# A change to a kernel

A Trainium2 kernel in raw Bass. Each change is traced through the code before it is run; then its result is given, and at the end why.

## The inputs

From the reference program:

~~~python
D_MODEL = 1024
BATCH = 1
SEQ = 256
DEPTH = 1
NORM_EPS = 1e-6
L2_EPS = 1e-6
ROPE_THETA = 500000.0
NEG_INF = -1e30
GDN_HEADS = 8
GDN_DK = 128
GDN_DV = 128
GDN_CONV = 4
GDN_CHUNK = 64
NSA_HEADS = 8
NSA_GROUPS = 2
NSA_REP = NSA_HEADS // NSA_GROUPS
NSA_DK = 128
NSA_DV = 128
ROT_DIM = NSA_DK // 4
CMP_LEN = 32
CMP_STRIDE = 16
SEL_LEN = 64
SEL_TOPK = 16
WINDOW = 512
Q_BLOCK = 128
SEL_FORCE = 1e4
MEM_LEN = 256
XATTN_HEADS = 4
XATTN_DH = 128
N_EXPERTS = 32
TOP_K = 4
D_EXPERT = D_MODEL
SWIGLU_LIMIT = 7.0
SWIGLU_ALPHA = 1.702
MOE_BLOCK = 256
IN_WIDTHS = (
    GDN_HEADS * GDN_DK,
    GDN_HEADS * GDN_DK,
    GDN_HEADS * GDN_DV,
    GDN_HEADS * GDN_DV,
    GDN_HEADS,
    GDN_HEADS,
    NSA_HEADS * NSA_DK,
    NSA_GROUPS * NSA_DK,
    NSA_GROUPS * NSA_DV,
    NSA_GROUPS * NSA_DK,
    NSA_GROUPS * NSA_DV,
    NSA_GROUPS * NSA_DK,
    NSA_GROUPS * NSA_DV,
    NSA_HEADS * 3,
    D_MODEL,
    D_MODEL,
)
D_IN = sum(IN_WIDTHS)
~~~

The reference program's inputs, by name, type and shape:

~~~text
x: float32 [1, 256, 1024]
mem: float32 [1, 256, 1024]
attn_norm_g: float32 [1, 1024]
w_in: float32 [1, 1024, 8744]
gdn_conv_w: float32 [1, 4, 3072]
gdn_a_log: float32 [1, 8]
gdn_dt_bias: float32 [1, 8]
gdn_norm_g: float32 [1, 128]
cmp_pe_k: float32 [1, 32, 128]
cmp_w1_k: float32 [1, 4096, 128]
cmp_w2_k: float32 [1, 128, 128]
cmp_pe_v: float32 [1, 32, 128]
cmp_w1_v: float32 [1, 4096, 128]
cmp_w2_v: float32 [1, 128, 128]
w_branch_a: float32 [1, 1024, 1024]
w_branch_b: float32 [1, 1024, 1024]
w_mix_out: float32 [1, 1024, 1024]
xattn_norm_g: float32 [1, 1024]
mem_norm_g: float32 [1, 1024]
xattn_w_q: float32 [1, 1024, 512]
xattn_w_kv: float32 [1, 1024, 1024]
xattn_w_o: float32 [1, 512, 1024]
ffn_norm_g: float32 [1, 1024]
router_w: float32 [1, 1024, 32]
router_b: float32 [1, 32]
w_gate_up: float32 [1, 32, 1024, 2048]
b_gate_up: float32 [1, 32, 2048]
w_down: float32 [1, 32, 1024, 1024]
b_down: float32 [1, 32, 1024]
final_norm_g: float32 [1024]
~~~

## The kernel

This version passes the check below. Parts that the changes do not touch are left out, as marked.

~~~python
import math
import numpy as np
import concourse.bass as bass
from concourse import mybir
from contextlib import ExitStack
P = 128
D = 1024
KT = D // P
SEQ = 256
TT = SEQ // P
HEADS = 8
GROUPS = 2
REP = HEADS // GROUPS
DH = 128
CONV = 4
ROT = 32
CMP_LEN, CMP_STRIDE = 32, 16
NCMP = (SEQ - CMP_LEN) // CMP_STRIDE + 1
XH = 4
NE = 32
TOPK = 4
# ... lines 22 to 29 left out
C_KC = C_NQ + D
KV = GROUPS * DH
C_VC, C_KS, C_VS, C_KW, C_VW = (C_KC + KV * i for i in range(1, 6))
C_NG = C_KC + 6 * KV
C_MA = C_NG + 3 * HEADS
C_MB = C_MA + D
K_ID, K_TRIU, K_STRICT, K_ONES, K_ZERO, K_CAUSAL, K_IOTA, K_CMPA = (P * i for i in range(8))
K_CMPM = K_CMPA + TT * NCMP
K_E = K_CMPM + TT * NCMP
K_SEL = K_E + NE
K_EPS = K_SEL + NE
NK = K_EPS + 1
R_ROT, R_COS, R_SIN = 0, ROT, ROT + SEQ
NR = ROT + 2 * SEQ
SLOT = 256
RING = 4
# ... lines 46 to 76 left out
def build(nc, a, dbg=None):
    f32, bf16, i32 = mybir.dt.float32, mybir.dt.bfloat16, mybir.dt.int32
    ALU, ACT, AX = mybir.AluOpType, mybir.ActivationFunctionType, mybir.AxisListType
    def cols(w, c0, k=KT, n=SLOT):
        return w[:, c0:c0 + n].rearrange("(k p) n -> p k n", p=P)
    w_in = a["w_in"]
    chunks = [cols(w_in, c) for c in range(0, 4 * D, SLOT)]
    chunks += [cols(w_in, C_NQ + c) for c in range(0, D, SLOT)]
    chunks += [cols(w_in, c) for c in (C_KC, C_VC, C_KS, C_KW)]
    chunks += [cols(w_in, C_MA + c) for c in range(0, D, SLOT)]
# ... lines 87 to 99 stand in the diff
    chunks += [cols(a["w_branch_b"], c) for c in range(0, D, SLOT)]
    N_MIX = len(chunks)
    chunks += [cols(a["w_mix_out"], c) for c in range(0, D, SLOT)]
    N_XQ = len(chunks)
    chunks += [cols(a["xattn_w_q"], c) for c in range(0, XH * DH, SLOT)]
    N_XO = len(chunks)
# ... lines 106 to 112 stand in the diff
    start_goal = [first_goal[1] + 50 * b + 2 for b in range(HEADS // 2)]
# ... lines 114 to 120 stand in the diff
    step_goal = [[ct_goal[-1] + 9 * i + 5, ct_goal[-1] + 9 * i + 9] for i in range(8)]
    all_goal = PRODUCTS * len(fillers)
    ctx = ExitStack()
    with ctx:
# ... lines 125 to 143 left out
        X = sb("X", [P, TT, D])
        hT = sb("hT", [P, KT, SEQ])
        C = sb("C", [P, NK])
        R = sb("R", [ROT, NR])
        ring = sb("ring", [P, RING, KT * SLOT])
# ... lines 149 to 155 left out
        w_rt = sb("w_rt", [P, KT, NE])
        TK = sb("TK", [P, 4, TT, HEADS])
        gates = sb("gates", [P, TT, 3 * HEADS])
        stat = sb("stat", [P, 5, 3, TT])
# ... lines 160 to 169 left out
        rowsA, rowsB, memx, Xn = E(P), E(P), E(TT, D), E(TT, D)
        mT = E(KT, SEQ)
# ... lines 172 to 199 left out
        vtok = E(2, TT, KV)
        blk = E(2, CMP_LEN, GROUPS * NCMP)
        S = [E(REP, SEQ) for _ in range(2)]
# ... lines 203 to 207 left out
        s1, s1g = E(2, GROUPS * NCMP), E(2, GROUPS * NCMP)
# ... lines 209 to 212 left out
        yaT, mixT = big[:, 8:16, :], big[:, 16:24, :]
        def tiles(i, *dims):
            v = big[:, i:i + 8, :].rearrange("p a b -> p (a b)")
            return v.rearrange("p (a b) -> p a b", b=dims[-1]) if len(dims) == 2 else v.rearrange("p (a b c) -> p a b c", b=dims[1], c=dims[2])
        x2n = tiles(0, TT, D)
# ... lines 218 to 226 stand in the diff
        blk_ok w1_act w2_mm w2_ok qcopy rope_mm rope_ok
        sc_mm sc_read mx_ok ex_ok pn_ok tp_mm tp_taken cs_mm cs_max cs_exp cs_ok ct_mm ct_ok pv_mm pv_ok
        zsig z_ok mb_ok mixed
        lg_mm lg_sub lg_exp lg_ok rk_mm pass_ok prep_ok
# ... lines 231 to 233 left out
        ring_in = [sem(f"ring_in{i}") for i in range(RING)]
        gu_in = [sem(f"gu_in{k}") for k in range(KT)]
        dn_in = [sem(f"dn_in{k}") for k in range(KT)]
        psum = ctx.enter_context(nc.psum_tensor("psum", [P, 8 * 512], f32))
        PB = [psum[:, 512 * i:512 * (i + 1)] for i in range(8)]
# ... lines 239 to 241 left out
        ones = C[:, K_ONES:K_ONES + P]
        eps = C[:, K_EPS:K_EPS + 1]
        one = C[:, K_ONES:K_ONES + 1]
        def gain(n):
            return colsA[:, CONV * 24 + 8 * n:CONV * 24 + 8 * n + 8]
# ... lines 247 to 251 left out
        x3n = M(TT, D)
# ... lines 253 to 265 left out
        fgb = rflat[:, 0:D]
        bselv = bselb.bitcast(bf16)
        rb = small[0:1, 0:NE]
        mbf = mb[:, :, :].rearrange("p a b -> p (a b)")
        at["rt"] = 0
        def RT(*dims):
# ... lines 272 to 281 stand in the diff
        wd = early[:, KT * 2 * D:EXPERT].rearrange("p (k n) -> p k n", k=KT)
        def sparse_step(i):
            g, br, t = i // 4, i // 2 % 2, i % 2
            return dict(q=lambda h: qr[:, g * REP + h, t * P:(t + 1) * P], k=lambda h: big[:, 20 + 2 * br + g, :],
                        n=t + 1, S=S[i % 2], PT=PT[br], t=t, gate=gates[:, t, :].rearrange("p (h b) -> p h b", b=3)[:, g * REP:(g + 1) * REP, 1 + br:2 + br])
        def memory_step(t):
            return dict(q=lambda h: xqT[:, h, t * P:(t + 1) * P], k=lambda h: xkT[:, h, :], n=TT, S=S2[t], PT=PTx, t=t, gate=None)
        steps = [sparse_step(i) for i in range(8)] + [memory_step(t) for t in range(TT)]
        smx, ssum = small[:, 64:72].rearrange("p (a b) -> p a b", a=2), small[:, 72:80].rearrange("p (a b) -> p a b", a=2)
        scope = dict(locals())
# ... lines 292 to 298 stand in the diff
                if n >= RING:
                    sp.wait_ge(s["proj_done"], n - RING + 1)
                k = src.shape[1]
                dst = ring[:, n % RING, 0:k * src.shape[2]].rearrange("p (k n) -> p k n", k=k)
                sp.dma_start(dst, src).then_inc(ring_in[n % RING], 16)
# ... lines 304 to 310 stand in the diff
                    sp.dma_start(w_rt[:, :, :], a["router_w"].rearrange("(k p) n -> p k n", p=P)).then_inc(s["rt_in"], 16)
                    sp.dma_start(rb, a["router_b"]).then_inc(s["rt_in"], 16)
            sp.wait_ge(s["pv_ok"], 4)
            sp.wait_ge(s["prep_ok"], 1)
            sp.wait_ge(s["mixed"], 4)
            for k in range(KT):
                sp.dma_start(wg[:, k, :], a["w_gate_up"][0, k * P:(k + 1) * P, :]).then_inc(gu_in[k], 16)
            for k in range(KT):
                sp.dma_start(wd[:, k, :], a["w_down"][0, k * P:(k + 1) * P, :]).then_inc(dn_in[k], 16)
            sp.wait_ge(s["proj_done"], N_END)
            sp.dma_start(fgb, a["final_norm_g"].rearrange("(o d) -> o d", o=1).to_broadcast([P, D])).then_inc(s["fg_in"], 16)
            def expert(n, e):
                for k in range(KT):
                    sp.wait_ge(s["gu_used"], n * KT + (k + 1 - KT))
                    sp.dma_start(wg[:, k, :], a["w_gate_up"][bass.ds(e, 1), k * P:(k + 1) * P, :].rearrange("o p n -> (o p) n")).then_inc(gu_in[k], 16)
                for k in range(KT):
                    sp.wait_ge(s["dn_used"], n * KT + (k + 1 - KT))
                    sp.dma_start(wd[:, k, :], a["w_down"][bass.ds(e, 1), k * P:(k + 1) * P, :].rearrange("o p n -> (o p) n")).then_inc(dn_in[k], 16)
            with sp.Fori(1, NE) as e:
                expert(e, e)
            sp.wait_ge(s["pass_ok"], 1)
            many = sp.value_load(npass[0:1, 0:1], min_val=0, max_val=SEQ)
            with sp.If(many > CAP):
# ... lines 334 to 347 stand in the diff
                return pe.matmul(out, lhsT, rhs, start=start, stop=stop)
            def tr(out, in_):
# ... lines 350 to 361 stand in the diff
            tr(PB[0][:, 0:P], rowsA)
            tr(PB[0][:, P:P + 65], rowsB[0:65, :]).then_inc(s["cols_tr"], 1)
            norm_T(0)
            pe.wait_ge(s["wba_in"], 32)
            pe.wait_ge(s["hT_n"], 4)
# ... lines 367 to 372 left out
            last.then_inc(s["ba_mm"], 1)
            def chunk(slot, nth, turn, src, tok=False, tiles=2, half=None, kt=KT):
                bank = PB[slot % 2]
                if half in (None, 0):
                    pe.wait_ge(ring_in[slot], nth)
                    pe.wait_ge(s["proj_taken"], turn)
# ... lines 379 to 387 left out
                if half in (None, 1):
                    last.then_inc(s["proj_done"], 1)
            def chunk_n(n, src, **kw):
                chunk(n % RING, 16 * (n // RING + 1), n + 1, src, **kw)
# ... lines 392 to 395 left out
            pe.wait_ge(s["tp_ok"], 1)
            pe.wait_ge(s["hT_n"], 8)
# ... lines 398 to 400 left out
            last.then_inc(s["tp_tr"], 1)
            filled = [0]
            def fill(goal):
                goal = min(goal, all_goal)
                for j in range(filled[0], goal):
                    n, i, k = fillers[j // PRODUCTS], j // KT % 2, j % KT
                    if (i, k) == (0, 0):
                        pe.wait_ge(ring_in[n % RING], 16 * (n // RING + 1))
                        pe.wait_ge(s["proj_taken"], n + 1)
                        if n == N_BA:
                            pe.wait_ge(s["z_ok"], 1)
                    out = PB[n % 2][:, i * SEQ:(i + 1) * SEQ]
                    src = mT if N_XKV <= n < N_VS else oaT if n >= N_BA else hT
                    if N_XKV + 2 <= n < N_VS:
                        last = mm(out, src[:, k, i * P:(i + 1) * P], rw(n % RING)[:, k, :], k == 0, k == KT - 1)
                    else:
                        last = mm(out, rw(n % RING)[:, k, i * P:(i + 1) * P], src[:, k, :], k == 0, k == KT - 1)
                    if (i, k) == (1, KT - 1):
                        last.then_inc(s["proj_done"], 1)
                filled[0] = max(filled[0], goal)
# ... lines 421 to 451 left out
            def after(b, part):
# ... lines 453 to 483 left out
                else:
                    pe.wait_ge(s["sqo_ok"], b + 1)
                    mm(PB[7], ones, flat2(sqo)).then_inc(s["so_mm"], 1)
# ... lines 487 to 495 left out
            for b in range(HEADS // 2):
# ... lines 497 to 503 left out
                for lv in range(1, LEVELS):
# ... lines 505 to 520 left out
                    fill(gap_goal[b][2 * lv - 1])
            for part in range(5):
# ... lines 523 to 542 stand in the diff
            mm(PB[4][:, 0:GROUPS * NCMP], w2[:, 0, :], s1[:, 0, :])
            for g in range(GROUPS):
                last = mm(PB[4][0:NCMP, 64 + g * DH:64 + (g + 1) * DH], s1[:, 1, g * NCMP:(g + 1) * NCMP], w2[:, 1, :])
            last.then_inc(s["w2_mm"], 1)
            fill(w2_goal)
            pe.wait_ge(s["rope_in"], 16)
            for r in range(6):
                if r >= 2:
                    pe.wait_ge(s["rope_ok"], r - 1)
                src = big[0:ROT, 8 + 2 * r:10 + 2 * r, :] if r < 4 else big[0:ROT, 20 + 2 * (r - 4):22 + 2 * (r - 4), :]
                mm(PB[2 + r % 2][0:ROT, :], R[:, R_ROT:R_ROT + ROT], src.rearrange("p a b -> p (a b)")).then_inc(s["rope_mm"], 1)
# ... lines 554 to 593 left out
            for g in range(GROUPS):
# ... lines 595 to 602 left out
                for h in range(REP):
                    o = PB[6 + h // 2][:, (h % 2) * SEQ:(h % 2 + 1) * SEQ]
                    mm(o, vc[:, g, :], PcT[:, g * REP + h, :], True, False)
                    for br in range(2):
                        mm(o, vtok[:, br, 0, g * DH:(g + 1) * DH], PT[br][:, 0, h, :], False, False)
# ... lines 608 to 621 stand in the diff
            pe.wait_ge(s["proj_taken"], N_XO + 2)
            scores(8)
# ... lines 624 to 627 left out
            for h in range(XH):
                o = PB[h // 2][:, (h % 2) * SEQ:(h % 2 + 1) * SEQ]
                for kt in range(TT):
                    last = mm(o, xv[:, kt, h * DH:(h + 1) * DH], PTx[:, kt, h, :], kt == 0, kt == 1)
# ... lines 632 to 653 stand in the diff
                    for tt in range(TT):
                        last = mm(PB[4 + k // 4][:, (k % 4) * P:(k % 4 + 1) * P], x3n[:, tt, k * P:(k + 1) * P], Pg[:, tt, :, :].rearrange("p a b -> p (a b)"), tt == 0, tt == 1)
# ... lines 656 to 713 left out
                    experts(t)
        @block.scalar
# ... lines 716 to 734 stand in the diff
            act.preload_act_table_set("natural_log_exp_and_others")
            act.wait_ge(s["sp_lin"], 1)
            fn(g1[:, 2, :], g1[:, 1, :], ACT.Exp, scale=-1.0)
            fn(abias[:, 2:3], abias[:, 0:1], ACT.Exp)
            act.drain()
            fn(g1[:, 3, :], g1[:, 2, :], ACT.Ln, bias=one[0:HEADS, :]).then_inc(s["sp_exp"], 1)
            act.wait_ge(s["gc_ok"], 1)
            fn(TP[:, 2, :], g1[:, 0, :], ACT.Exp)
            fn(g1[:, 2, :], GB[:, 0, :], ACT.Exp).then_inc(s["gc_exp"], 1)
            for h in range(HEADS):
                act.dma_start(GBrow[:, h, :], GB[h:h + 1, :, :].rearrange("p a b -> p (a b)")).then_inc(s["gbrow_in"], 16)
            act.wait_ge(s["pads"], 1)
            act.preload_act_table(ACT.Sigmoid)
            with act.Fori(0, 3) as it:
                for j in range(RING):
                    act.wait_ge(s["proj_done"], 4 * it + (j + 1))
                    act.wait_ge(s["conv_ok"], 4 * it + (j + 1))
                    fn(raw[:, j % 2, :, CONV - 1:], PB[j % 2].rearrange("p (a b) -> p a b", b=SEQ)).then_inc(s["proj_taken"], 1)
                    act.wait_ge(s["conv_ok"], 4 * it + (j + 3))
                    fn(csg[:, j % 2, :], cy[:, j % 2, :], ACT.Sigmoid).then_inc(s["sig_ok"], 1)
# ... lines 755 to 761 stand in the diff
                    n = fillers[drained[0]]
                    act.wait_ge(s["proj_done"], n + 1)
                    if n < N_XKV:
                        i = 2 * (n - N_Z)
                        fn(flat2(big[:, i:i + 2, :]), PB[n % 2]).then_inc(s["proj_taken"], 1)
                    elif n < N_XKV + 2:
                        act.wait_ge(s["qd_ok"], 4)
                        i = 2 * (n - N_XKV)
                        fn(flat2(xkT[:, i:i + 2, :]), PB[n % 2]).then_inc(s["proj_taken"], 1)
                    elif n < N_VS:
# ... lines 772 to 778 stand in the diff
                        fn(flat2(yaT[:, i:i + 2, :]), PB[n % 2]).then_inc(s["proj_taken"], 1)
                    drained[0] += 1
            for i in range(HEADS):
# ... lines 782 to 785 left out
                act.drain()
                fn(lnr[i % 2], lnr[i % 2], ACT.Exp, scale=-0.5).then_inc(s["rinv_g"], 1)
                act.wait_ge(s["dd_ok"], i + 1)
                fn(EDm[:, i, :, :], ddh[i % 2], ACT.Exp)
                fn(eG[:, i, :], PB[2 + i % 2][:, P:SEQ], ACT.Exp).then_inc(s["ed_ok"], 1)
                out(table_goal[i])
            def after(b, part):
# ... lines 793 to 798 left out
                elif part == 3:
                    act.wait_ge(s["o_mm"], b + 1)
                    fn(flat2(sqo), PB[5], ACT.Square).then_inc(s["sqo_ok"], 1)
                elif part == 4:
                    act.wait_ge(s["so_mm"], b + 1)
                    fn(flat2(lno), PB[7], ACT.Ln, scale=1.0 / DH, bias=eps)
                    act.drain()
                    fn(lno, lno, ACT.Exp, scale=-0.5).then_inc(s["lno_ok"], 1)
# ... lines 807 to 822 left out
                out(tail_goal[part])
            out(delta_goal)
# ... lines 825 to 837 stand in the diff
            fn(vc, PB[4][0:NCMP, 64:64 + KV].rearrange("p (a b) -> p a b", b=DH)).then_inc(s["w2_ok"], 1)
            out(cs_goal)
            act.wait_ge(s["cs_max"], 1)
            fn(sc, sc, ACT.Exp).then_inc(s["cs_exp"], 1)
            for r in range(4):
                act.wait_ge(s["ct_mm"], r + 1)
                fn(PcT[:, 2 * r:2 * r + 2, :].rearrange("p a b -> p (a b)"), PB[6 + r % 2][0:NCMP, :]).then_inc(s["ct_ok"], 1)
# ... lines 845 to 870 left out
            out(all_goal)
            act.preload_act_table(ACT.Sigmoid)
# ... lines 873 to 879 stand in the diff
                fn(xqT[:, i:i + 2, :].rearrange("p a b -> p (a b)"), PB[n % 2]).then_inc(s["proj_taken"], 1)
            exps(8)
            exps(9)
            turned(8)
            turned(9)
            for h in range(0, XH, 2):
# ... lines 886 to 892 stand in the diff
                act.wait_ge(s["pgt_mm"], t + 1)
                fn(PGT.rearrange("p a b c -> p (a b c)"), PB[2]).then_inc(s["pgt_ok"], 1)
                for e in range(2):
                    act.wait_ge(s["act_g"], 2 * t + (e + 1))
                    fn(sg, gg, ACT.Sigmoid, scale=ALPHA).then_inc(s["act_s"], 1)
# ... lines 898 to 905 left out
            many = act.value_load(npass[0:1, 0:1], min_val=0, max_val=SEQ)
            with act.If(many > CAP):
# ... lines 908 to 914 stand in the diff
            def tt(out, a0, a1, op):
                return dve.tensor_tensor(out, a0, a1, op)
            def ts(out, a0, s1, op, s2=None, op2=None):
                return dve.tensor_scalar(out, a0, s1, s2, op) if op2 is None else dve.tensor_scalar(out, a0, s1, s2, op, op2)
            def stt(out, a0, sc_, a1, op, op2):
                return dve.scalar_tensor_tensor(out, a0, sc_, a1, op, op2)
            def bc(v, n):
# ... lines 922 to 942 stand in the diff
            dr()
            stt(g1[:, 1, :], g1[:, 0, :], -1.0, g1[:, 0, :], ALU.mult, ALU.max).then_inc(s["sp_lin"], 1)
            dve.wait_ge(s["sp_exp"], 1)
            stt(g1[:, 2, :], g1[:, 0, :], 0.0, g1[:, 3, :], ALU.max, ALU.add)
# ... lines 947 to 957 left out
            dve.tensor_copy(TP[:, 1, :], GB[:, 0, :]).then_inc(s["gc_ok"], 1)
            dve.wait_ge(s["gc_exp"], 1)
            tt(TP[:, 3, :], g1[:, 2, :], GB[:, 1, :], ALU.mult).then_inc(s["tp_ok"], 1)
            dve.sem_inc(s["conv_ok"], 2)
            with dve.Fori(0, 3) as it:
                for j in range(RING):
                    dve.wait_ge(s["proj_taken"], 4 * it + (j + 3))
                    dve.wait_ge(s["mul_ok"], 4 * it + (j + 1))
                    for tap in range(CONV):
                        for i in range(2):
# ... lines 968 to 970 left out
                            last = ts(y, x, w, ALU.mult) if tap == 0 else stt(y, x, w, y, ALU.mult, ALU.add)
                        if tap < CONV - 1:
# ... lines 973 to 980 stand in the diff
            for i in range(HEADS):
                dve.wait_ge(s["bc_mm"], i + 1)
# ... lines 983 to 989 left out
                if i < 4:
                    stt(f, f, SCALE, flat2(lnr[i % 2]), ALU.mult, ALU.mult).then_inc(s["qk_ok"], 1)
# ... lines 992 to 997 left out
            def before(b, part):
# ... lines 999 to 1018 left out
                elif part == 3:
                    dr()
                    tt(Um[B], mid(ident, 4), dd, ALU.subtract).then_inc(s["u0_ok"], 1)
                elif part == 4:
                    tt(qd[B], cT[:, e, P:SEQ], eG[:, e, :], ALU.mult).then_inc(s["qd_ok"], 1)
            def after(b, part):
# ... lines 1025 to 1027 left out
                elif part == 2:
                    dve.wait_ge(s["ws_mm"], b + 1)
                    tt(vn, u[:, 1:4:2, :], PB[6][:, 0:SEQ].rearrange("p (a b) -> p a b", b=P), ALU.subtract).then_inc(s["vn_ok"], 1)
# ... lines 1031 to 1036 left out
            for b in range(HEADS // 2):
                B = b % 2
                for lv in range(1, LEVELS):
                    for half in range(2):
                        gap = 2 * lv - 2 + half
                        if half:
# ... lines 1043 to 1045 left out
                            tt(flat2(Um[B]), flat2(Um[B]), PB[4], ALU.subtract).then_inc(s["tu_ok"], 1)
# ... lines 1047 to 1052 left out
            dve.wait_ge(s["proj_taken"], N_XKV + 2)
            for v in range(2):
                for g in range(GROUPS):
                    win = big[:, 16 + 2 * v + g, :].rearrange("p (m b) -> p b m", b=CMP_STRIDE)
                    for half in range(2):
                        l = slice(half * CMP_STRIDE, (half + 1) * CMP_STRIDE)
                        pe_cols = colsB[:, CMP_LEN * v + half * CMP_STRIDE:CMP_LEN * v + (half + 1) * CMP_STRIDE]
                        last = tt(blk[:, v, l, g * NCMP:(g + 1) * NCMP], win[:, :, half:half + NCMP], bc(pe_cols, NCMP), ALU.add)
                last.then_inc(s["blk_ok"], 1)
            dve.wait_ge(s["zsig"], 1)
            tt(zs, zs, big[:, 0:8, :], ALU.mult)
# ... lines 1064 to 1070 stand in the diff
            cos, sin = R[:, R_COS:R_COS + SEQ], R[:, R_SIN:R_SIN + SEQ]
            for r in range(6):
                i = 8 + 2 * r if r < 4 else 20 + 2 * (r - 4)
                src = big[0:ROT, i:i + 2, :]
                dst = qr[0:ROT, 2 * r:2 * r + 2, :] if r < 4 else src
# ... lines 1076 to 1079 left out
                tt(dst, rt1, rt2, ALU.add).then_inc(s["rope_ok"], 1)
# ... lines 1081 to 1090 left out
            tt(sc2, sc2, bc(r1, NCMP), ALU.subtract).then_inc(s["cs_max"], 1)
# ... lines 1092 to 1104 left out
            tt(sc2, sc2, bc(r2, NCMP), ALU.mult).then_inc(s["cs_ok"], 1)
            def maxima(i):
# ... lines 1107 to 1112 left out
                src = psum[:, o:o + REP * w].rearrange("p (a b) -> p a b", b=w)
                dst = st["S"][:, :, 0:w]
                if i < 8:
                    m = C[:, K_CAUSAL - (n - 1) * P:K_CAUSAL + P]
                    stt(dst, src, SCALE, mid(m, REP), ALU.mult, ALU.add).then_inc(s["sc_read"], 1)
                else:
                    ts(dst, src, SCALE, ALU.mult).then_inc(s["sc_read"], 1)
# ... lines 1120 to 1122 left out
                ts(smx[:, i % 2, :], smx[:, i % 2, :], -1.0, ALU.mult).then_inc(s["mx_ok"], 1)
            def weights(i):
                st = steps[i]
                dst = st["S"][:, :, 0:st["n"] * P]
# ... lines 1127 to 1133 left out
                tt(dst, dst, bc(r, st["n"] * P), ALU.mult).then_inc(s["pn_ok"], 1)
# ... lines 1135 to 1141 left out
            dve.wait_ge(s["proj_taken"], N_BB + 2)
            for n in range(N_BB, N_MIX):
                f = slice(2 * (n - N_BB), 2 * (n - N_BB) + 2)
                dve.wait_ge(s["proj_done"], n + 1)
# ... lines 1146 to 1189 stand in the diff
            dr()
            dve.tensor_reduce(rsum, gate, AX.X, ALU.add)
            dr()
            dve.reciprocal(rsum, rsum)
# ... lines 1194 to 1201 stand in the diff
            dr()
            dve.tensor_copy(npass[0:1, 0:1], cmax[0:1, :]).then_inc(s["pass_ok"], 1)
            for p in range(PASSES):
                e = slice(p * NE, (p + 1) * NE)
# ... lines 1206 to 1226 left out
            def swiglu(t, e):
                dve.wait_ge(s["gu_used"], 16 * t + 8 * (e + 1))
                ts(gg, PB[0], LIMIT, ALU.min).then_inc(s["act_g"], 1)
                ts(uu, PB[1], LIMIT, ALU.min, -LIMIT, ALU.max).then_inc(s["gu_taken"], 1)
# ... lines 1231 to 1251 left out
            dve.sem_inc(s["gu_taken"], 1)
            dve.sem_inc(s["acc_ok"], 1)
# ... lines 1254 to 1259 left out
            many = dve.value_load(npass[0:1, 0:1], min_val=0, max_val=SEQ)
            with dve.If(many > CAP):
# ... lines 1262 to 1272 stand in the diff
                return pool.tensor_tensor(out, a0, a1, op)
            for n, src in ((0, "gdn_conv_w"), *enumerate(("attn_norm_g", "xattn_norm_g", "mem_norm_g", "ffn_norm_g"), 1)):
                r0, r1 = (0, CONV * 24) if n == 0 else (CONV * 24 + 8 * n - 8, CONV * 24 + 8 * n)
                v = a[src].rearrange("t (c d) -> (t c) d", d=P)
                pool.dma_start(rowsA[r0:r1, :], v).then_inc(s["rows_in"], 16)
            pool.dma_start(rowsB[0:32, :], a["cmp_pe_k"]).then_inc(s["rows_in"], 16)
            pool.dma_start(rowsB[32:64, :], a["cmp_pe_v"]).then_inc(s["rows_in"], 16)
            pool.dma_start(rowsB[64:65, :], a["gdn_norm_g"]).then_inc(s["rows_in"], 16)
            pool.dma_start(w_ba, cols(w_in, C_B, n=2 * HEADS)).then_inc(s["wba_in"], 16)
            pool.dma_start(w_ng, cols(w_in, C_NG, n=3 * HEADS)).then_inc(s["wba_in"], 16)
            pool.dma_start(abias[:, 0:1], a["gdn_a_log"].rearrange("o h -> h o")).then_inc(s["ab_in"], 16)
            pool.dma_start(abias[:, 1:2], a["gdn_dt_bias"].rearrange("o h -> h o")).then_inc(s["ab_in"], 16)
            pool.sem_inc(s["mul_ok"], 2)
            pool.memset(raw, 0.0).then_inc(s["pads"], 1)
# ... lines 1287 to 1290 left out
            pool.drain()
# ... lines 1292 to 1305 left out
            pool.wait_ge(s["proj_taken"], N_XKV + 2)
            pool.tensor_copy(qr, big[:, 8:16, :]).then_inc(s["qcopy"], 1)
            pool.wait_ge(s["w1_act"], 2)
            for c in range(3):
                src = a["b_gate_up"][:, c * D:(c + 1) * D] if c < 2 else a["b_down"]
                bs = bspl[:, c * D:(c + 1) * D]
                for i in range(3):
                    pool.dma_start(btmp[i * NE:(i + 1) * NE, :], src).then_inc(s["bias_in"], 16)
# ... lines 1314 to 1346 left out
~~~

## The check

Each version is built for the chip and then run in the instruction-level simulator with its race detector on. The run must end, and the outputs must be finite and agree with the reference within bounds. A version can fail by a data race, a semaphore race, a deadlock, NaN or inf, wrong values, a read of memory that it has not written, or a refusal by the build. The simulator fills memory that was never written with NaN and refuses most reads of bytes that still belong to an earlier tile. The race detector takes semaphore waits and drains, with what follows from them, as order. Queue order serves between TensorE's matmuls and transposes, except in the row-tile case below; on another engine it does not order a compute instruction's write after an earlier compute instruction's read, whatever the distance. It also counts as data races, when nothing orders them, two engines on one PSUM bank and 32-partition quadrant, reads included; two matmuls from different row tiles of one tiling mode into one bank and quadrant; and two Pool instructions in which different Q7 cores both read or both write the same 16 partitions, the cores being counted from each operand's start partition. A wait on an engine's compute instruction covers its earlier compute instructions. Most reads of SBUF or PSUM bytes last written under another tensor's name are refused, padding included.

## Change 1, to the kernel above

~~~diff
--- before.py
+++ after.py
@@ -87,13 +87,13 @@
     N_XKV = len(chunks)
     chunks += [cols(a["xattn_w_kv"], c) for c in range(0, 2 * XH * DH, SLOT)]
     N_VS = len(chunks)
-    chunks += [cols(w_in, c) for c in (C_VS, C_VW)]
-    N_W1 = len(chunks)
+    w1 = []
     for w in (a["cmp_w1_k"], a["cmp_w1_v"]):
         v = w.rearrange("(l d) f -> d l f", d=DH)
-        chunks += [v[:, l:l + CMP_LEN // 2, :] for l in (0, CMP_LEN // 2)]
-    N_MB = len(chunks)
-    chunks += [cols(w_in, C_MB + c) for c in range(0, D, SLOT)]
+        w1 += [v[:, l:l + CMP_LEN // 2, :] for l in (0, CMP_LEN // 2)]
+    w_mb = [cols(w_in, C_MB + c) for c in range(0, D, SLOT)]
+    chunks += [w1[0], cols(w_in, C_VS), w1[1], cols(w_in, C_VW), w1[2], w_mb[0], w1[3], *w_mb[1:]]
+    W1_AT, V_AT, MB_AT = ([N_VS + i for i in l] for l in ((0, 2, 4, 6), (1, 3), (5, 7, 8, 9)))
     N_BA = len(chunks)
     chunks += [cols(a["w_branch_a"], c) for c in range(0, D, SLOT)]
     N_BB = len(chunks)
@@ -106,7 +106,7 @@
     chunks += [cols(a["xattn_w_o"], c) for c in range(0, D, SLOT)]
     N_END = len(chunks)
     N_Z = 4 * D // SLOT - 4
-    fillers = [*range(N_Z, N_VS), *range(N_MB, N_BB)]
+    fillers = [*range(N_Z, N_VS), *MB_AT, *range(N_BA, N_BB)]
     PRODUCTS = 2 * KT
     table_goal = [8 * (i + 1) for i in range(HEADS)]
     first_goal = [table_goal[-1] + 6, table_goal[-1] + 12]
@@ -114,7 +114,8 @@
     gap_goal = [[start_goal[b] + 8 * (g // 2) + (3, 8)[g % 2] for g in range(2 * LEVELS - 2)] for b in range(HEADS // 2)]
     tail_goal = [gap_goal[-1][-1] + 6 * (i + 1) for i in range(5)]
     delta_goal = PRODUCTS * (N_VS - N_Z)
-    w1_goal, w2_goal = delta_goal + 4, delta_goal + 8
+    mb_goal = delta_goal + PRODUCTS
+    w1_goal, w2_goal = mb_goal + 4, mb_goal + 8
     rope_goal = [w2_goal + 2 * (i + 1) for i in range(6)]
     cs_goal = rope_goal[-1] + 20
     ct_goal = [cs_goal + 2 * (i + 1) for i in range(4)]
@@ -218,9 +219,9 @@
         S2 = [big[:, 8 + 4 * i:12 + 4 * i, :] for i in range(2)]
         PTx = tiles(16, TT, XH, SEQ)
         xqT, xoT = big[:, 24:28, :], big[:, 28:32, :]
-        names = """c_in rope_in rows_in x_in mem_in wba_in ab_in w2_in rt_in gbrow_in bias_in fg_in out_out
+        names = """x1_in c_in rope_in rows_in x_in mem_in wba_in ab_in w2_in rt_in gbrow_in bias_in fg_in out_out
         cols_tr cols_ok sq_n rinv_n xn_n tr_n hT_n
-        ba_mm ba_sig sp_lin sp_exp gc_ok gc_exp tp_ok tp_tr tk_ok pads
+        res_mm res_ok ba_mm ba_sig sp_lin sp_exp gc_ok gc_exp tp_ok tp_tr tk_ok pads
         proj_done proj_taken conv_ok sig_ok mul_ok
         lv_in sq_ok ss_mm rinv_g qk_ok bc_mm dd_ok ed_ok tab_ok pre_mm qkm_ok kd_ok vt_mm vb_ok u0_ok qd_ok t0_mm t0_ok lt_ok m1_mm m1_ok c_mm tu_ok
         u_mm u_ok w_ok s_mm s_ok ws_mm vn_ok o_mm sqo_ok so_mm lno_ok oa_ok
@@ -272,10 +273,12 @@
             return part(mbf, "rt", *dims)
         PASSES = SEQ // CAP
         NT = PASSES * NE + 2
-        lg, lw, msk, oh, eqm, cand, gate = (RT(TT, NE) for _ in range(7))
+        lg, lw, msk, cand, gate = (RT(TT, NE) for _ in range(5))
+        lwp, left = RT(TT, NE + 4), RT(TT, NE + 4)
+        top = RT(TT, 8)
         rankT, gateT = RT(NT, TT), RT(NT, TT)
         selT = RT(NT)
-        mx, m1, rsum = (RT(TT) for _ in range(3))
+        rsum = RT(TT)
         cmax = RT(1)
         npass = sb("npass", [1, 1], i32)
         wg = early[:, 0:KT * 2 * D].rearrange("p (k n) -> p k n", k=KT)
@@ -292,7 +295,8 @@
         block = ctx.enter_context(nc.Block())
         @block.sync
         def _(sp):
-            sp.dma_start(X[:, :, :], a["x"].rearrange("o (t p) d -> p (o t) d", p=P)).then_inc(s["x_in"], 16)
+            for t in range(TT):
+                sp.dma_start(X[:, t, :], a["x"][0, t * P:(t + 1) * P, :]).then_inc(s[("x_in", "x1_in")[t]], 16)
             sp.dma_start(C[:, :], a["tab"]).then_inc(s["c_in"], 16)
             sp.dma_start(memx, a["mem"].rearrange("o (t p) d -> p (o t) d", p=P)).then_inc(s["mem_in"], 16)
             for n, src in enumerate(chunks):
@@ -304,7 +308,7 @@
                 if n == RING:
                     sp.dma_start(levels, a["levels"]).then_inc(s["lv_in"], 16)
                     sp.dma_start(R[:, :], a["rope"]).then_inc(s["rope_in"], 16)
-                if n == N_VS:
+                if n == W1_AT[3]:
                     sp.wait_ge(s["oa_ok"], 4)
                     sp.dma_start(w2[:, 0, :], a["cmp_w2_k"]).then_inc(s["w2_in"], 16)
                     sp.dma_start(w2[:, 1, :], a["cmp_w2_v"]).then_inc(s["w2_in"], 16)
@@ -334,14 +338,10 @@
                 with sp.Fori(1, SEQ // CAP) as p:
                     with sp.Fori(0, NE) as e:
                         expert(p * NE + e, e)
-            sp.wait_ge(s["fin_ok"], 1)
-            sp.dma_start(a["out"].rearrange("o (t p) d -> p (o t) d", p=P), X[:, :, :]).then_inc(s["out_out"], 16)
-            if dbg:
-                for name, ap in dbg(scope):
-                    sp.dma_start(a["dbg_" + name], ap).then_inc(s["out_out"], 16)
-                sp.wait_ge(s["out_out"], 16 * (1 + len(dbg(scope))))
-            else:
-                sp.wait_ge(s["out_out"], 16)
+            for t in range(TT):
+                sp.wait_ge(s["fin_ok"], t + 1)
+                sp.dma_start(a["out"][0, t * P:(t + 1) * P, :], X[:, t, :]).then_inc(s["out_out"], 16)
+            sp.wait_ge(s["out_out"], 16 * TT)
         @block.tensor
         def _(pe):
             def mm(out, lhsT, rhs, start=True, stop=True):
@@ -350,12 +350,14 @@
                 n = in_.shape[0]
                 return pe.transpose(out, in_, C[0:n, K_ID:K_ID + n])
             def norm_T(n):
+                for t in range(TT):
+                    turn_tile(n, t)
+            def turn_tile(n, t):
                 src = x3n if n == 3 else Xn if n < 2 else x2n
-                pe.wait_ge(s["xn_n"], n + 1)
-                for b in range(4):
-                    for k in range(2):
-                        for t in range(TT):
-                            last = tr(PB[2 + b][:, k * SEQ + t * P:k * SEQ + (t + 1) * P], src[:, t, (2 * b + k) * P:(2 * b + k + 1) * P])
+                pe.wait_ge(s["xn_n"], 2 * n + t + 1)
+                for j in range(2):
+                    for k in range(4):
+                        last = tr(PB[2 + 2 * t + j][:, k * P:(k + 1) * P], src[:, t, (4 * j + k) * P:(4 * j + k + 1) * P])
                     last.then_inc(s["tr_n"], 1)
             pe.wait_ge(s["c_in"], 16)
             pe.wait_ge(s["rows_in"], 16 * 8)
@@ -523,20 +525,23 @@
                 after(3, part)
                 fill(tail_goal[part])
             fill(delta_goal)
-            for n in range(N_VS, N_W1):
-                chunk_n(n, hT, tok=True)
+            def compress(i):
+                n, v = W1_AT[i], i // 2
+                pe.wait_ge(ring_in[n % RING], 16 * (n // RING + 1))
+                if i % 2 == 0:
+                    pe.wait_ge(s["blk_ok"], v + 1)
+                for l in range(16):
+                    last = mm(PB[4 + v][:, 0:GROUPS * NCMP], ring[:, n % RING, l * P:(l + 1) * P], blk[:, v, 16 * (i % 2) + l, :], i % 2 == 0 and l == 0, i % 2 == 1 and l == 15)
+                last.then_inc(s["proj_done"], 1)
             pe.wait_ge(s["oa_ok"], 4)
             pe.wait_ge(s["tu_ok"], 6 * 4)
-            for v in range(2):
-                pe.wait_ge(s["blk_ok"], v + 1)
-                for l in range(CMP_LEN):
-                    n = N_W1 + 2 * v + l // 16
-                    if l % 16 == 0:
-                        pe.wait_ge(ring_in[n % RING], 16 * (n // RING + 1))
-                    w = ring[:, n % RING, (l % 16) * P:(l % 16 + 1) * P]
-                    last = mm(PB[4 + v][:, 0:GROUPS * NCMP], w, blk[:, v, l, :], l == 0, l == CMP_LEN - 1)
-                    if l % 16 == 15:
-                        last.then_inc(s["proj_done"], 1)
+            compress(0)
+            chunk_n(V_AT[0], hT, tok=True)
+            compress(1)
+            chunk_n(V_AT[1], hT, tok=True)
+            compress(2)
+            fill(mb_goal)
+            compress(3)
             fill(w1_goal)
             pe.wait_ge(s["w1_act"], 2)
             pe.wait_ge(s["w2_in"], 32)
@@ -608,14 +613,29 @@
                         last = mm(o[:, P:SEQ], vtok[:, br, 1, g * DH:(g + 1) * DH], PT[br][:, 1, h, P:SEQ], False, br == 1)
                     if h % 2:
                         last.then_inc(s["pv_mm"], 1)
+            def into_stream(n0, src, kt, n):
+                pe.wait_ge(s["proj_taken"], n0 + 2)
+                for t in range(TT):
+                    for c in range(4):
+                        slot = (n0 + c) % RING
+                        w = ring[:, slot, 0:kt * SLOT].rearrange("p (k n) -> p k n", k=kt)
+                        if t == 0:
+                            pe.wait_ge(ring_in[slot], 16 * ((n0 + c) // RING + 1))
+                        for k in range(kt):
+                            last = mm(PB[6 * t + c // 2][:, (c % 2) * SLOT:(c % 2 + 1) * SLOT], src[:, k, t * P:(t + 1) * P], w[:, k, :], k == 0, k == kt - 1)
+                        if t == 1:
+                            last.then_inc(s["proj_done"], 1)
+                        elif c % 2:
+                            last.then_inc(s["res_mm"], 1)
+                        if t == 1 and c == (1 if kt == KT else 2):
+                            turn_tile(n, 0)
             fill(all_goal)
             pe.wait_ge(s["pv_ok"], 4)
             for n in range(N_BB, N_MIX):
                 chunk_n(n, obT)
             pe.wait_ge(s["mixed"], 4)
-            for n in range(N_MIX, N_XQ):
-                chunk_n(n, mixT, tok=True)
-            norm_T(2)
+            into_stream(N_MIX, mixT, KT, 2)
+            turn_tile(2, 1)
             pe.wait_ge(s["hT_n"], 12)
             for n in range(N_XQ, N_XO):
                 chunk_n(n, hT)
@@ -632,22 +652,24 @@
                 if h % 2:
                     last.then_inc(s["pv_mm"], 1)
             pe.wait_ge(s["pv_ok"], 6)
-            for n in range(N_XO, N_END):
-                chunk_n(n, xoT, tok=True, kt=XH)
-            norm_T(3)
-            pe.wait_ge(s["hT_n"], 16)
+            into_stream(N_XO, xoT, XH, 3)
             pe.wait_ge(s["rt_in"], 32)
-            for t in range(TT):
-                mm(PB[0][:, t * NE:(t + 1) * NE], C[0:1, K_ONES:K_ONES + P], rb, True, False)
+            pe.wait_ge(s["proj_taken"], N_END + 2)
+            for t in range(TT):
+                if t:
+                    turn_tile(3, 1)
+                mm(PB[t][:, 0:NE], C[0:1, K_ONES:K_ONES + P], rb, True, False)
                 for k in range(KT):
-                    last = mm(PB[0][:, t * NE:(t + 1) * NE], hT[:, k, t * P:(t + 1) * P], w_rt[:, k, :], False, k == KT - 1)
-            last.then_inc(s["lg_mm"], 1)
+                    if k % 4 == 0:
+                        pe.wait_ge(s["hT_n"], 13 + 2 * t + k // 4)
+                    last = mm(PB[t][:, 0:NE], hT[:, k, t * P:(t + 1) * P], w_rt[:, k, :], False, k == KT - 1)
+                last.then_inc(s["lg_mm"], 1)
             pe.wait_ge(s["lg_ok"], 1)
-            mm(PB[1][:, 0:NE], C[:, K_STRICT:K_STRICT + P], msk[:, 0, :])
-            mm(PB[1][:, NE:2 * NE], ones, msk[:, 0, :], True, False)
-            mm(PB[1][:, NE:2 * NE], C[:, K_STRICT:K_STRICT + P], msk[:, 1, :], False, True)
-            mm(PB[1][:, 2 * NE:3 * NE], ones, msk[:, 0, :], True, False)
-            mm(PB[1][:, 2 * NE:3 * NE], ones, msk[:, 1, :], False, True).then_inc(s["rk_mm"], 1)
+            mm(PB[2][:, 0:NE], C[:, K_STRICT:K_STRICT + P], msk[:, 0, :])
+            mm(PB[2][:, NE:2 * NE], ones, msk[:, 0, :], True, False)
+            mm(PB[2][:, NE:2 * NE], C[:, K_STRICT:K_STRICT + P], msk[:, 1, :], False, True)
+            mm(PB[2][:, 2 * NE:3 * NE], ones, msk[:, 0, :], True, False)
+            mm(PB[2][:, 2 * NE:3 * NE], ones, msk[:, 1, :], False, True).then_inc(s["rk_mm"], 1)
             def gather(t):
                 pe.wait_ge(s["pg_ok"], t + 1)
                 for k in range(KT):
@@ -716,19 +738,19 @@
         def _(act):
             def fn(out, in_, f=ACT.Copy, **kw):
                 return act.activation(out, in_, f, **kw)
-            def norm(n, src, junk):
-                for t in range(TT):
-                    fn(junk[:, t, :], src[:, t, :], ACT.Square, accum_out=stat[:, n, 0, t:t + 1])
+            def norm(n, t, src, junk):
+                fn(junk[:, t, :], src[:, t, :], ACT.Square, accum_out=stat[:, n, 0, t:t + 1])
                 act.drain()
                 if n == 0:
                     act.wait_ge(s["c_in"], 16)
-                fn(stat[:, n, 1, :], stat[:, n, 0, :], ACT.Ln, scale=1.0 / D, bias=eps)
+                fn(stat[:, n, 1, t:t + 1], stat[:, n, 0, t:t + 1], ACT.Ln, scale=1.0 / D, bias=eps)
                 act.drain()
-                fn(stat[:, n, 2, :], stat[:, n, 1, :], ACT.Exp, scale=-0.5).then_inc(s["rinv_n"], 1)
+                fn(stat[:, n, 2, t:t + 1], stat[:, n, 1, t:t + 1], ACT.Exp, scale=-0.5).then_inc(s["rinv_n"], 1)
             act.sem_inc(s["proj_taken"], 2)
-            act.wait_ge(s["x_in"], 16)
             act.preload_act_table_set("natural_log_exp_and_others")
-            norm(0, X, Xn)
+            for t in range(TT):
+                act.wait_ge(s[("x_in", "x1_in")[t]], 16)
+                norm(0, t, X, Xn)
             act.wait_ge(s["ba_mm"], 1)
             fn(GB[:, 1, :], PB[6][0:HEADS, 0:SEQ], ACT.Sigmoid)
             fn(gates[:, :, :], PB[7][:, 0:TT * 3 * HEADS].rearrange("p (t n) -> p t n", t=TT), ACT.Sigmoid).then_inc(s["ba_sig"], 1)
@@ -755,7 +777,8 @@
             act.preload_act_table_set("natural_log_exp_and_others")
             act.wait_ge(s["mem_in"], 16)
             act.wait_ge(s["tr_n"], 4)
-            norm(1, memx, Xn)
+            for t in range(TT):
+                norm(1, t, memx, Xn)
             drained = [0]
             def out(goal):
                 while PRODUCTS * (drained[0] + 1) <= min(goal, all_goal):
@@ -772,7 +795,7 @@
                         i = SLOT * (n - N_XKV - 2)
                         fn(xv[:, :, i:i + SLOT], PB[n % 2].rearrange("p (a b) -> p a b", b=SLOT)).then_inc(s["proj_taken"], 1)
                     elif n < N_BA:
-                        i = 2 * (n - N_MB)
+                        i = 2 * MB_AT.index(n)
                         fn(flat2(mb[:, i:i + 2, :]), PB[n % 2]).then_inc(s["proj_taken"], 1)
                     else:
                         i = 2 * (n - N_BA)
@@ -825,13 +848,20 @@
             act.preload_act_table(ACT.Sigmoid)
             act.wait_ge(s["oa_ok"], 4)
             fn(zs, big[:, 0:8, :], ACT.Sigmoid).then_inc(s["zsig"], 1)
-            for n in range(N_VS, N_W1):
-                act.wait_ge(s["proj_done"], n + 1)
-                fn(vtok[:, n - N_VS, :, :].rearrange("p a b -> p (a b)"), PB[n % 2]).then_inc(s["proj_taken"], 1)
+            for i in range(2):
+                act.wait_ge(s["proj_done"], W1_AT[i] + 1)
+                if i == 0:
+                    act.drain().then_inc(s["proj_taken"], 1)
+                else:
+                    fn(s1g[:, 0, :], PB[4][:, 0:GROUPS * NCMP], ACT.Sigmoid).then_inc(s["proj_taken"], 1)
+                act.wait_ge(s["proj_done"], V_AT[i] + 1)
+                fn(vtok[:, i, :, :].rearrange("p a b -> p (a b)"), PB[V_AT[i] % 2]).then_inc(s["proj_taken"], 1)
             fn(big[:, 24:32, :], big[:, 24:32, :], ACT.Sigmoid)
-            for v in range(2):
-                act.wait_ge(s["proj_done"], N_W1 + 2 * v + 2)
-                fn(s1g[:, v, :], PB[4 + v][:, 0:GROUPS * NCMP], ACT.Sigmoid).then_inc(s["proj_taken"], 2)
+            act.wait_ge(s["proj_done"], W1_AT[2] + 1)
+            act.drain().then_inc(s["proj_taken"], 1)
+            out(mb_goal)
+            act.wait_ge(s["proj_done"], W1_AT[3] + 1)
+            fn(s1g[:, 1, :], PB[5][:, 0:GROUPS * NCMP], ACT.Sigmoid).then_inc(s["proj_taken"], 1)
             act.preload_act_table_set("natural_log_exp_and_others")
             act.wait_ge(s["w2_mm"], 1)
             fn(ccT, PB[4][:, 0:GROUPS * NCMP])
@@ -873,7 +903,9 @@
             fn(mb[:, :, :], mb[:, :, :], ACT.Sigmoid).then_inc(s["mb_ok"], 1)
             act.preload_act_table_set("natural_log_exp_and_others")
             act.wait_ge(s["proj_taken"], N_XQ + 2)
-            norm(2, X, x2n)
+            norm(2, 0, X, x2n)
+            act.wait_ge(s["res_ok"], 1)
+            norm(2, 1, X, x2n)
             for n in range(N_XQ, N_XO):
                 act.wait_ge(s["proj_done"], n + 1)
                 i = 2 * (n - N_XQ)
@@ -886,7 +918,9 @@
                 act.wait_ge(s["pv_mm"], 5 + h // 2)
                 fn(xoT[:, h:h + 2, :].rearrange("p a b -> p (a b)"), PB[h // 2]).then_inc(s["pv_ok"], 1)
             act.wait_ge(s["proj_taken"], N_END + 2)
-            norm(3, X, x3n)
+            norm(3, 0, X, x3n)
+            act.wait_ge(s["res_ok"], 2)
+            norm(3, 1, X, x3n)
             act.wait_ge(s["lg_sub"], 1)
             fn(gate, lw, ACT.Exp).then_inc(s["lg_exp"], 1)
             def experts(t):
@@ -908,7 +942,8 @@
                 with act.Fori(NE // 2, PASSES * (NE // 2)) as t:
                     experts(t)
             act.wait_ge(s["fin_acc"], 1)
-            norm(4, X, hT[:, :, :].rearrange("p (t k) n -> p t (k n)", t=TT))
+            for t in range(TT):
+                norm(4, t, X, hT[:, :, :].rearrange("p (t k) n -> p t (k n)", t=TT))
         @block.vector
         def _(dve):
             dr = dve.drain
@@ -922,21 +957,23 @@
                 return v.unsqueeze(len(v.shape)).to_broadcast([*v.shape, n])
             def mid(v, n):
                 return v.unsqueeze(1).to_broadcast([v.shape[0], n, *v.shape[1:]])
-            def scale_rows(n, src, dst):
-                dve.wait_ge(s["rinv_n"], n + 1)
-                for t in range(TT):
-                    last = ts(dst[:, t, :], src[:, t, :], stat[:, n, 2, t:t + 1], ALU.mult)
-                last.then_inc(s["xn_n"], 1)
-            def norm_out(n, dst):
-                for b in range(4):
-                    dve.wait_ge(s["tr_n"], 4 * n + b + 1)
-                    gcol = {0: gain(0), 1: gain(2), 2: gain(1), 3: gain(3)}[n]
-                    tt(dst[:, 2 * b:2 * b + 2, :], PB[2 + b].rearrange("p (a b) -> p a b", b=SEQ), bc(gcol[:, 2 * b:2 * b + 2], SEQ), ALU.mult).then_inc(s["hT_n"], 1)
+            def scale_rows(n, t, src, dst):
+                dve.wait_ge(s["rinv_n"], 2 * n + t + 1)
+                ts(dst[:, t, :], src[:, t, :], stat[:, n, 2, t:t + 1], ALU.mult).then_inc(s["xn_n"], 1)
+            def norm_out(n, t, dst):
+                gcol = {0: gain(0), 1: gain(2), 2: gain(1), 3: gain(3)}[n]
+                for j in range(2):
+                    dve.wait_ge(s["tr_n"], 4 * n + 2 * t + j + 1)
+                    f = slice(4 * j, 4 * j + 4)
+                    tt(dst[:, f, t * P:(t + 1) * P], PB[2 + 2 * t + j].rearrange("p (a b) -> p a b", b=P), bc(gcol[:, f], P), ALU.mult).then_inc(s["hT_n"], 1)
+            for t in range(TT):
+                scale_rows(0, t, X, Xn)
             dve.wait_ge(s["cols_tr"], 1)
             dve.tensor_copy(colsA[:, :], PB[0][:, 0:P])
             dve.tensor_copy(colsB[:, :], PB[0][:, P:P + 65])
-            scale_rows(0, X, Xn)
-            norm_out(0, hT)
+            dr()
+            for t in range(TT):
+                norm_out(0, t, hT)
             dve.wait_ge(s["ba_sig"], 1)
             dve.wait_ge(s["ab_in"], 32)
             ts(g1[:, 0, :], PB[6][0:HEADS, SEQ:2 * SEQ], abias[:, 1:2], ALU.add)
@@ -973,8 +1010,10 @@
                             dr()
                     last.then_inc(s["conv_ok"], 1)
             dve.wait_ge(s["mem_in"], 16)
-            scale_rows(1, memx, Xn)
-            norm_out(1, mT)
+            for t in range(TT):
+                scale_rows(1, t, memx, Xn)
+            for t in range(TT):
+                norm_out(1, t, mT)
             dve.wait_ge(s["tp_tr"], 1)
             dve.tensor_copy(TK[:, :, :, :].rearrange("p a b c -> p (a b c)"), PB[6][:, 0:4 * TT * HEADS]).then_inc(s["tk_ok"], 1)
             dr()
@@ -1064,7 +1103,7 @@
             dr()
             stt(flat2(oaT), flat2(oaT), colsB[:, 2 * CMP_LEN:2 * CMP_LEN + 1], flat2(zs), ALU.mult, ALU.mult).then_inc(s["z_ok"], 1)
             for v in range(2):
-                dve.wait_ge(s["proj_taken"], N_W1 + 2 * v + 4)
+                dve.wait_ge(s["proj_taken"], W1_AT[2 * v + 1] + 3)
                 tt(s1[:, v, :], s1g[:, v, :], PB[4 + v][:, 0:GROUPS * NCMP], ALU.mult).then_inc(s["w1_act"], 1)
             dve.wait_ge(s["qcopy"], 1)
             dve.wait_ge(s["rope_in"], 16)
@@ -1146,44 +1185,50 @@
                 tt(flat2(mixT[:, f, :]), flat2(mb[:, f, :]), PB[n % 2], ALU.mult).then_inc(s["proj_taken"], 1)
                 dr()
                 tt(mixT[:, f, :], mixT[:, f, :], yaT[:, f, :], ALU.add).then_inc(s["mixed"], 1)
-            def residual(n0, n1):
-                for n in range(n0, n1):
-                    dve.wait_ge(s["proj_done"], n + 1)
-                    v = X[:, :, (n - n0) * SLOT:(n - n0 + 1) * SLOT]
-                    tt(v, v, PB[n % 2].rearrange("p (a b) -> p a b", b=SLOT), ALU.add).then_inc(s["proj_taken"], 1)
-            residual(N_MIX, N_XQ)
-            scale_rows(2, X, x2n)
-            norm_out(2, hT)
+            def residual(n0, nth, t):
+                for j in range(2):
+                    if t == 0:
+                        dve.wait_ge(s["res_mm"], 2 * nth + j + 1)
+                    else:
+                        dve.wait_ge(s["proj_done"], n0 + 2 * j + 2)
+                    v = X[:, t, j * 512:(j + 1) * 512]
+                    last = tt(v, v, PB[6 * t + j], ALU.add)
+                    if t == 0:
+                        last.then_inc(s["proj_taken"], 2)
+                if t:
+                    last.then_inc(s["res_ok"], 1)
+            residual(N_MIX, 0, 0)
+            scale_rows(2, 0, X, x2n)
+            norm_out(2, 0, hT)
+            residual(N_MIX, 0, 1)
+            scale_rows(2, 1, X, x2n)
+            norm_out(2, 1, hT)
             maxima(8)
             maxima(9)
             weights(8)
             weights(9)
-            residual(N_XO, N_END)
-            scale_rows(3, X, x3n)
-            norm_out(3, hT)
-            dve.wait_ge(s["lg_mm"], 1)
-            lps = PB[0][:, 0:TT * NE].rearrange("p (a b) -> p a b", b=NE)
-            dve.tensor_copy(lg, lps)
-            dve.tensor_copy(lw, lps)
-            dve.memset(msk, 0.0)
-            dr()
-            for r in range(TOPK):
-                dve.tensor_reduce(mx, lw, AX.X, ALU.max)
+            dve.memset(lwp[:, :, NE:], 3e38)
+            residual(N_XO, 1, 0)
+            scale_rows(3, 0, X, x3n)
+            norm_out(3, 0, hT)
+            residual(N_XO, 1, 1)
+            def choose(t):
+                dve.wait_ge(s["lg_mm"], t + 1)
+                dve.tensor_copy(lg[:, t, :], PB[t][:, 0:NE])
+                dve.tensor_copy(lwp[:, t, 0:NE], PB[t][:, 0:NE])
                 dr()
-                if r == 0:
-                    dve.tensor_copy(m1, mx)
-                tt(eqm, lw, bc(mx, NE), ALU.is_equal)
+                dve.max(top[:, t, :], lg[:, t, :])
                 dr()
-                stt(cand, eqm, -1024.0, mid(C[:, K_E:K_E + NE], TT), ALU.mult, ALU.add)
+                ts(lw[:, t, :], lg[:, t, :], top[:, t, 0:1], ALU.subtract)
+                dve.memset(top[:, t, TOPK:], 3e38)
                 dr()
-                dve.tensor_reduce(rsum, cand, AX.X, ALU.min)
+                dve.match_replace(left[:, t, :], top[:, t, :], lwp[:, t, :], -3e38)
                 dr()
-                tt(oh, cand, bc(rsum, NE), ALU.is_equal)
-                dr()
-                tt(msk, msk, oh, ALU.add)
-                stt(lw, oh, -3e38, lw, ALU.mult, ALU.add)
-                dr()
-            tt(lw, lg, bc(m1, NE), ALU.subtract).then_inc(s["lg_sub"], 1)
+                return tt(msk[:, t, :], left[:, t, 0:NE], lg[:, t, :], ALU.is_lt)
+            scale_rows(3, 1, X, x3n)
+            choose(0)
+            norm_out(3, 1, hT)
+            choose(1).then_inc(s["lg_sub"], 1)
             dr().then_inc(s["lg_ok"], 1)
             dve.wait_ge(s["lg_exp"], 1)
             tt(gate, gate, msk, ALU.mult)
@@ -1194,8 +1239,8 @@
             dr()
             tt(gate, gate, bc(rsum, NE), ALU.mult)
             dve.wait_ge(s["rk_mm"], 1)
-            stt(cand.rearrange("p a b -> p (a b)"), PB[1][:, 0:TT * NE], 1.0, msk.rearrange("p a b -> p (a b)"), ALU.add, ALU.mult)
-            dve.tensor_reduce(cmax[0:1, :], PB[1][0:1, 2 * NE:3 * NE], AX.X, ALU.max)
+            stt(cand.rearrange("p a b -> p (a b)"), PB[2][:, 0:TT * NE], 1.0, msk.rearrange("p a b -> p (a b)"), ALU.add, ALU.mult)
+            dve.tensor_reduce(cmax[0:1, :], PB[2][0:1, 2 * NE:3 * NE], AX.X, ALU.max)
             dve.memset(rankT[:, PASSES * NE:, :], -1.0)
             dve.memset(gateT[:, PASSES * NE:, :], 0.0)
             dve.memset(selT[:, PASSES * NE:], 0.0)
@@ -1262,11 +1307,10 @@
                 with dve.Fori(NE // 2, PASSES * (NE // 2)) as t:
                     experts(t)
             dr().then_inc(s["fin_acc"], 1)
-            dve.wait_ge(s["rinv_n"], 5)
             dve.wait_ge(s["fg_in"], 16)
             for t in range(TT):
-                last = stt(X[:, t, :], X[:, t, :], stat[:, 4, 2, t:t + 1], fgb, ALU.mult, ALU.mult)
-            last.then_inc(s["fin_ok"], 1)
+                dve.wait_ge(s["rinv_n"], 9 + t)
+                stt(X[:, t, :], X[:, t, :], stat[:, 4, 2, t:t + 1], fgb, ALU.mult, ALU.mult).then_inc(s["fin_ok"], 1)
         @block.gpsimd
         def _(pool):
             def tt(out, a0, a1, op=ALU.mult):
~~~

### Trace

1. Hunks in order.
- Chunk list: w1 chunks interleaved with V and MB chunks; new W1_AT, V_AT, MB_AT.
- fillers and goals: MB_AT; mb_goal added; w1_goal and later goals move by 16.
- Semaphores x1_in, res_mm, res_ok.
- Router tiles in mbf: lwp, left, top in; oh, eqm, mx, m1 out.
- SP: X loaded and stored per tile; w2 load moved to chunk 38.
- PE: turn_tile (PB2..PB5), compress (PB4, PB5), into_stream (PB0, PB1, PB6, PB7), logits in PB[t], ranks in PB2.
- ACT: per-tile norm, new drain order for chunks 32..38.
- DVE: per-tile scale_rows/norm_out, residual, choose with max and match_replace, final scaling per tile.

2. Chunk numbers. 16+4+4+4 gives N_XKV=28 and N_VS=32. Then w1 is 32, 34, 36, 38; V is 33, 35; MB is 37, 39, 40, 41; N_BA=42, N_BB=46, N_MIX=50, N_XQ=54, N_XO=56, N_END=60. A w1 chunk is 16*128=2048 elements, which is KT*SLOT. PE order is compress(0), V 33, compress(1), V 35, compress(2), `fill(mb_goal)` (37), compress(3), then 39..41. proj_done therefore rises in chunk order, as the ring's wait `n - RING + 1` needs.

3. proj_taken starts at 2. ACT: drain for 32 gives 35, vtok gives 36, s1g gives 37, vtok gives 38, drain for 36 gives 39, `out(mb_goal)` gives 40, s1g[1] gives 41. Chunk 35 in PB1 waits for 36, so 33 has been taken; chunk 37 waits for 38, so 35 has been taken; 39 waits for 40; 40 waits for 41. DVE waits `W1_AT[2 * v + 1] + 3` = 37 and 41, which are exactly the s1g increments; its reads of PB4 and PB5 thus follow ACT's reads. Closed.

4. Can compress meet an older reader of PB4 or PB5? PE waits `oa_ok` 4 and `tu_ok` 24 before compress(0), and blk_ok before each v. blk_ok depends on proj_taken 30, which ACT reaches in out(delta_goal), before its own oa_ok wait. No cycle. `w2_mm` overwrites PB4 only after w1_act 2.

5. The w2 load: SP waits oa_ok 4 after issuing chunk 38. Chunk 38 itself needs proj_done 35, past PE's own oa_ok wait. PE needs chunk 39 for fill(w1_goal), issued after the w2 loads, which depend on nothing later. No cycle.

6. Goals: delta 320, mb 336, w1 340, w2 344, rope up to 356, cs 376, ct up to 384, step 7 up to 456. all_goal is 16*28=448, and both fill and out take the minimum. In fill(cs_goal), item 23 (chunk 41) starts at 368 and needs chunk 39 taken; ACT's out(cs_goal) drains 39 and 40 after w2_ok. Item 24 (42) starts past 384 and needs chunk 40 taken, already so. Later items keep the phase modulo 16, one chunk ahead. The step-loop drain calls are left out, but their phase is unchanged.

7. Draining BA one chunk earlier writes yaT = big[8:16] earlier. Who still reads it? qcopy, the rope reads and the products behind `cs_mm`. The first two precede cs/ct work, the products behind `cs_mm` precede ct_mm on PE, and ACT has waited for ct_mm before item 24 can drain. `MB_AT.index(n)` gives 0..3 for 37, 39, 40, 41, matching w_mb's order.

8. Norm counts: xn_n and rinv_n rise twice per norm, tr_n and hT_n four times. turn_tile waits 2n+t+1; norm_out waits 4n+2t+j+1; both agree. Tile 0 uses PB2/PB3 and tile 1 PB4/PB5, so DVE's read and PE's next writes lie in different banks. DVE now scales before copying the columns, with `dr()` before gain is read. PE's hT_n 4 wait also covers DVE's PB0 copy before chunk 0. For norm 1, ACT waits tr_n 4 before writing junk into Xn.

9. into_stream(50): proj_taken is 52 at the start. t=0 writes PB0 (c=0,1) and PB1 (c=2,3) and raises res_mm at odd c. All four ring slots can be loaded: chunk 53 needs proj_done 50 only. DVE's t=0 adds raise proj_taken to 54, then 56. ACT's norm(2,0) waits 56; the wait also covers DVE's earlier add. Tile 1 goes to PB6 and PB7, free since pv_ok 4.

10. Is there a cycle at `turn_tile(n, 0)` inside t=1? It needs xn_n 5, from scale_rows(2,0), from ACT, from DVE's t=0 adds; none needs PE's later work. DVE's norm_out(2,0) then takes tr_n 9 and 10, residual t=1 waits proj_done 52 and 54, res_ok lets ACT do tile 1, and PE's turn_tile(2,1) waits xn_n 6. It closes.

11. Second stream: XQ drains give proj_taken 58; adds give 62. Slots 0..3 hold 56..59; the t=1 waits are 58 and 60; the turn at c=2 needs xn_n 7 and precedes nothing DVE needs for it. PB0/PB1 are free by pv_ok 6. ACT now writes x3n while PE may still read xoT (big[28:32]) and the ring. Is x3n over those bytes? The definition of M is left out; x3n is its first tile, so no printed line puts it there.

12. Column mapping: chunk c lands in PB[c//2], half c%2; residual j adds to X columns 512j..512j+511. This agrees. The two groups in one bank run one after the other, so the second start clears only bits of a finished sum, as the Trainium skill's PSUM page describes.

13. Logits: PB[t], one bias matmul with start, then eight accumulating. Waits 13+2t+k//4 give 13, 14 and 15, 16, matching hT_n. DVE runs scale_rows(3,1) before choose(0), so PE's turn_tile(3,1) is not blocked by choose(0); choose(0) needs lg_mm 1, issued before that turn. choose(0) reads PB0 while PE writes PB4, PB5, PB1. No conflict and no cycle.

14. choose on values. max gives eight sorted values; entries 4..7 become 3e38. lwp is 32 logits plus four pads of 3e38. match_replace replaces one occurrence per value: the four best logits and the four pads. `is_lt` against lg then marks exactly four, ties included as separate occurrences. 3e38 is finite in fp32. The lw subtraction reads top[0:1], disjoint from the memset. Drains stand between each dependent pair. msk is fully written, so its removed memset is not missed. The lwp pads are set after the mixing reads of mb, with intervening drains and waits. left and top are written before being read.

15. Space in mbf: five 64s, two 72s, 16 and 2 against seven 64s and 6: growth is 28 elements per partition. The capacity total needs CAP, left out; growth is small. Any use of oh, eqm, mx or m1 in omitted lines cannot be seen.

16. lg_sub rides on choose(1)'s last instruction and covers both lw tiles; lg_ok is a drain. Ranks go into PB2, last read by norm_out(3,0), before lg_ok. Later PB2 use for PGT follows Pg, built from results after cand and cmax; its exact wait is left out, though a wait on later DVE work covers these reads.

17. Ending: rinv_n 9 and 10 match `9 + t`; DVE overwrites X tile 0 only after ACT's read. SP waits fin_ok 1, 2 and finally out_out 32, the full count of both DMAs. x_in and x1_in are separate semaphores, each full at 16.

18. No fault was found. The riskiest new access is the transposition of tile 0 in the middle of the second tile's products, with DVE and ACT in turn; `pe.wait_ge(s["xn_n"], 2 * n + t + 1)` closes it, since nothing it waits for needs later PE work. The remaining doubt is the unseen placement of x3n. The forecast is that it passes.

Verdict before the run: it passes the check (chance of passing: 82 in 100).

### Result

The version passed the check.

## Why change 1 passed

A near version failed with a semaphore race:

~~~text
SemaphoreRace: Activation (I-3119) increments semaphore 134:proj_taken from 34 to 35 and is not ordered after PE (I-1600)'s wait for it >= 34, which can be met by Activation (I-3112) (incremented it to 33), Activation (I-3114) (incremented it to 34) and also by Activation (I-3112) (incremented it to 33) and this update: on hardware the wait may pass after either.
~~~

From that version to this one:

~~~diff
--- before.py
+++ after.py
@@ -852,5 +852,5 @@
                 act.wait_ge(s["proj_done"], W1_AT[i] + 1)
                 if i == 0:
-                    act.sem_inc(s["proj_taken"], 1)
+                    act.drain().then_inc(s["proj_taken"], 1)
                 else:
                     fn(s1g[:, 0, :], PB[4][:, 0:GROUPS * NCMP], ACT.Sigmoid).then_inc(s["proj_taken"], 1)
@@ -859,5 +859,5 @@
             fn(big[:, 24:32, :], big[:, 24:32, :], ACT.Sigmoid)
             act.wait_ge(s["proj_done"], W1_AT[2] + 1)
-            act.sem_inc(s["proj_taken"], 1)
+            act.drain().then_inc(s["proj_taken"], 1)
             out(mb_goal)
             act.wait_ge(s["proj_done"], W1_AT[3] + 1)
~~~

The easiest place to break was the hand-over of `proj_taken` for the first w1 chunk of each pair, which ACT marks as taken without reading a bank. For chunks 32 and 36 it runs `act.drain().then_inc(s["proj_taken"], 1)`.

Chunk 33 waits for `proj_taken` 34 before writing PB1, which ACT's copy of chunk 31 raises. ACT's next increment, to 35, stands for chunk 32.

In the near version that increment was `act.sem_inc(s["proj_taken"], 1)`. The message says PE's wait for 34 can be met by the increments to 33 and 34, or by the one to 33 and this update. The increment to 35 was thus not ordered after the one to 34, which sits on ACT's copy of chunk 31 into `xv`.

The deciding rule comes from the message and the check, which counts drains as order. The Trainium skill's PSUM page says the sequencer waits only for dispatch of earlier instructions, so an increment there can fire early, and that a standalone barrier belongs on a drain. With the drain, 35 follows completion of the copy that gives 34.

The second drain, for chunk 36, likewise keeps 39 behind the vtok copy that gives 38, on which chunk 37 waits.

The trace in hindsight. The forecast was right, but the deciding place was only counted. Step 3 lists "drain for 32 gives 35" and checks the values; it does not ask whether the increment could overtake the copy that gives 34, which the drain prevents. Its counts 35 to 41 recompute correctly.

Step 11's "the turn at c=2 needs xn_n 7" is right: 2*3+0+1 is 7.

Steps 8, 9, 10, 13 and 17 recount correctly. Step 4 places `proj_taken` 30 too late: it comes with chunk 27, item 15 of the fillers, which ACT drains once a goal reaches 256, so by `out(tail_goal[part])` at the latest and not first in `out(delta_goal)`; its order before ACT's `oa_ok` wait holds all the same.

Steps 6, 11, 15 and 16 left points to omitted lines: the step-loop drains, the place of x3n, the size of mbf with other uses of the dropped tiles, and the wait before PGT. The pass settles these for the simulator, not for a chip.

To carry over. Where an engine signals a semaphore on behalf of work it did not do, between increments carried by its own compute instructions, check that the bare increment sits on a drain, or is otherwise ordered after the earlier increment or after the wait that the earlier increment serves, so that it cannot arrive before the earlier instruction's increment and satisfy a wait meant for that one.
